# A change to a kernel

A Trainium2 kernel in Tile. Each change is traced through the code before it is run; then its result is given, and at the end why.

## The inputs

From the reference program:

~~~python
D_MODEL = 1024
BATCH = 1
SEQ = 1024
DEPTH = 2
N_META = 16
NORM_EPS = 1e-6
SSM_D_INNER = 2 * D_MODEL
SSM_HEAD_DIM = 64
SSM_HEADS = SSM_D_INNER // SSM_HEAD_DIM
SSM_GROUPS = 4
SSM_HEADS_PER_GROUP = SSM_HEADS // SSM_GROUPS
SSM_STATE = 128
SSM_CONV = 4
SSM_CHUNK = 256
SSM_CONV_DIM = SSM_D_INNER + 2 * SSM_GROUPS * SSM_STATE
SSM_IN_DIM = SSM_D_INNER + SSM_CONV_DIM + SSM_HEADS
SB_HEAD_DIM = 64
SB_HEADS = D_MODEL // SB_HEAD_DIM
SB_WIDTH = SB_HEADS * SB_HEAD_DIM
SB_Q_BLOCK = 128
D_FF = 256 * ((8 * D_MODEL // 3 + 255) // 256)
FFN_CONV = 3
kernel_name = 'hybrid_ssd_stickbreaking_yoco'
_drawn_inputs = setup_inputs
def setup_inputs(seed: int = 0) -> dict:
    key = jax.random.key(seed)
    ks = jax.random.split(key, 32)
    n_a = DEPTH // 2
    n_b = DEPTH - n_a
    f32 = jnp.float32
    def nrm(k, shape, scale):
        return jax.random.normal(k, shape, f32) * scale
    def gain(k, shape):
        return 1.0 + 0.02 * jax.random.normal(k, shape, f32)
    dt0 = jnp.exp(jax.random.uniform(ks[6], (n_a, SSM_HEADS), f32, np.log(1e-3), np.log(1e-1)))
    dt_bias = dt0 + jnp.log(-jnp.expm1(-dt0))
    return {
        'x': jax.random.normal(ks[0], (BATCH, SEQ, D_MODEL), f32),
        'meta_tokens': nrm(ks[1], (N_META, D_MODEL), 1.0),
        'ssd_norm': gain(ks[2], (n_a, D_MODEL)),
        'ssd_w_in': nrm(ks[3], (n_a, D_MODEL, SSM_IN_DIM), D_MODEL ** -0.5),
        'ssd_conv_w': nrm(ks[4], (n_a, SSM_CONV, SSM_CONV_DIM), SSM_CONV ** -0.5),
        'ssd_conv_b': nrm(ks[5], (n_a, SSM_CONV_DIM), 0.02),
        'ssd_dt_bias': dt_bias,
        'ssd_a_log': jnp.log(jax.random.uniform(ks[7], (n_a, SSM_HEADS), f32, 1.0, 16.0)),
        'ssd_d_skip': jax.random.uniform(ks[8], (n_a, SSM_HEADS), f32, 0.5, 1.5),
        'ssd_gate_norm': gain(ks[9], (n_a, SSM_D_INNER)),
        'ssd_w_out': nrm(ks[10], (n_a, SSM_D_INNER, D_MODEL), SSM_D_INNER ** -0.5),
        'kv_norm': gain(ks[11], (D_MODEL,)),
        'w_kv': nrm(ks[12], (D_MODEL, 2 * SB_WIDTH), D_MODEL ** -0.5),
        'sb_norm': gain(ks[13], (n_b, D_MODEL)),
        'sb_w_q': nrm(ks[14], (n_b, D_MODEL, SB_WIDTH), D_MODEL ** -0.5),
        'sb_w_o': nrm(ks[15], (n_b, SB_WIDTH, D_MODEL), SB_WIDTH ** -0.5),
        'ffn_norm': gain(ks[16], (DEPTH, D_MODEL)),
        'ffn_w_up': nrm(ks[17], (DEPTH, D_MODEL, 2 * D_FF), D_MODEL ** -0.5),
        'ffn_conv_w': nrm(ks[18], (DEPTH, FFN_CONV, 2 * D_FF), FFN_CONV ** -0.5),
        'ffn_conv_b': nrm(ks[19], (DEPTH, 2 * D_FF), 0.02),
        'ffn_w_down': nrm(ks[20], (DEPTH, D_FF, D_MODEL), D_FF ** -0.5),
        'final_norm': gain(ks[21], (D_MODEL,)),
    }
def setup_inputs(seed=0):
    import zlib
    import numpy as np
    out = dict(_drawn_inputs(seed))
    spreads = {}
    factors = {'ssd_gate_norm': 3.409,
     'kv_norm': 6.223,
     'sb_norm': 8.0,
     'ffn_norm': 3.678,
     'ffn_conv_b': 3.706,
     'final_norm': 2.754}
    for name, (base, spread) in spreads.items():
        noise = np.random.default_rng([zlib.crc32(name.encode()), seed]).standard_normal(out[name].shape)
        drawn = base * np.exp(spread * noise) if base else spread * noise
        out[name] = jnp.asarray(drawn.astype(out[name].dtype))
    for name, factor in factors.items():
        out[name] = (out[name] * factor).astype(out[name].dtype)
    return out
~~~

## The kernel

This version passes the check below. Parts that the changes do not touch are left out, as marked.

~~~python
from contextlib import ExitStack
from itertools import chain, cycle
import concourse.bass as bass
import concourse.tile as tile
from concourse import mybir
from concourse._compat import with_exitstack
F32 = mybir.dt.float32
F32R = mybir.dt.float32r
AF = mybir.ActivationFunctionType
ALU = mybir.AluOpType
P = 128
D = 1024
KD = D // P
META = 16
SEQ = 1024
L = META + SEQ
EPS = 1e-6
CB = 116
CH = [(c * CB, min(CB, L - c * CB)) for c in range(9)]
TT = [(0, 348), (348, 348), (696, 344)]
TW = 352
QW = 1056
HALO = 4
NQ = 28
NFT = 12
HB = 2
FW = 264
class Tokens:
    def __init__(self, at, lead):
        self.at, self.lead = at, lead
        self.n = L - at
        self.half, self.tile = self.n // 2, self.n // 4
        self.wide = [(t, self.tile) for t in (0, self.tile)] if self.half > 512 else [(0, self.half)]
    def span(self, j):
        a = self.lead if j == 0 else 0
        return self.tile * j - a, self.tile + a
    def part(self, x):
        a = self.lead if x == 0 else 0
        return self.half * x - a, self.half + a
FFN = Tokens(0, 0), Tokens(META, HB)
GROUPS = 4
GH = 8
HEADS = GROUPS * GH
DI = 2048
ST = 128
FF = 2816
KF = FF // P
PAIRS = 8
SMB, LGB = 3, 2
NPOOL = 3
DT0 = 0
LAG = 2
NW = 8
SUMS = ((6, 1), (3, 6), (7, 6), (3, 5), (5, 7)), ((4, 7), (2, 1))
LPOOL = ((2, 2), (2, 4), (2, 6), (2, 7))
ORD = ((0, 0), (1, 0), (0, 1), (1, 1), (0, 2), (1, 2))
XB, SQD = 9, (1, 4, 7)
SCALE = 0.125
SHARES = (3,) + 7 * (2,) + (1,), 3 * (4, 3, 3), 3 * (4, 3, 3), (3,) + 7 * (2,) + (3,)
PIECE = 256
_PAR = {}
# ... lines 62 to 69 left out
NPAR = _n
def pieces(eng, out, x, y, op):
    n = out.shape[1]
    size = 1
    for d in out.shape[2:]:
        size *= d
    step = max(1, PIECE // size)
    for a in range(0, n, step):
        c = slice(a, min(a + step, n))
        eng.tensor_tensor(out[:, c], x[:, c], y[:, c], op=op)
class Trunk:
    def __init__(self, ctx, tc, a):
        self.tc, self.nc, self.a = tc, tc.nc, a
        nc = self.nc
        self.cp = ctx.enter_context(tc.tile_pool(name="cp", bufs=1))
        self.qp = ctx.enter_context(tc.tile_pool(name="qp", bufs=NQ))
        self.tmps = ctx.enter_context(tc.tile_pool(name="up", bufs=8))
        self.wp = ctx.enter_context(tc.tile_pool(name="wp", bufs=3))
        self.mp = ctx.enter_context(tc.tile_pool(name="mp", bufs=2, space=bass.MemoryType.PSUM))
        self.sp = ctx.enter_context(tc.tile_pool(name="sp", bufs=SMB, space=bass.MemoryType.PSUM))
        self.dp = ctx.enter_context(tc.tile_pool(name="dp", bufs=1, space=bass.MemoryType.DRAM))
# ... lines 91 to 93 left out
    def nm(self, s):
        self.n += 1
        return f"{s}_{self.n}"
    def Q(self, s, dt=F32):
        return self.qp.tile([P, QW], dt, tag="Q", name=self.nm(s))
    def tmp(self, s):
        return self.tmps.tile([P, TW], F32, tag="U", name=self.nm(s))
    def mm(self, s="mm"):
        return self.mp.tile([P, 512], F32, tag="mm", name=self.nm(s))
    def sm(self, s="sm"):
        return self.sp.tile([P, 512], F32, tag="sm", name=self.nm(s))
    def lg(self, s="lg"):
        return self.sp.tile([P, 512], F32, tag="lg", name=self.nm(s), bufs=LGB)
    def ex(self, s="ex"):
        return self.sp.tile([P, 512], F32, tag="ex", name=self.nm(s), bufs=1)
    def small(self, s):
        return self.cp.tile([P, 4], F32, tag=s, name=self.nm(s), bufs=4)
    def par(self, name, i=0, w=1):
        o, _ = _PAR[name]
        return self.params[:, o + i : o + i + w]
    def consts(self):
        nc, cp = self.nc, self.cp
        self.params = cp.tile([P, NPAR], F32, tag="params", name="params")
        nc.gpsimd.dma_start(self.params, self.a["params"])
        self.ident = cp.tile([P, P], F32, tag="ident", name="ident")
# ... lines 119 to 121 left out
        self.one = cp.tile([P, 1], F32, tag="one", name="one")
        nc.vector.memset(self.one, 1.0)
        self.ones = cp.tile([P, P], F32, tag="ones", name="ones")
        nc.vector.memset(self.ones, 1.0)
        self.eps = cp.tile([P, 1], F32, tag="eps", name="eps")
        nc.vector.memset(self.eps, EPS)
        self.zero = cp.tile([P, HALO], F32, tag="zero", name="zero")
        nc.vector.memset(self.zero, 0.0)
        self.past = cp.tile([P, CB], F32, tag="past", name="past")
# ... lines 131 to 133 left out
    def load_w(self, src, n, gain=None, out=None):
        nc = self.nc
        w32 = self.wp.tile([P, 1024], F32, tag="w32", name=self.nm("w32"))
        nc.sync.dma_start(w32[:, :n], src)
        if gain is not None:
            v = w32[:, :n].rearrange("p (k c) -> p k c", k=KD)
            g = gain.unsqueeze(2).to_broadcast([P, KD, n // KD])
            pieces(nc.gpsimd, v, v, g, ALU.mult)
        wh, wl = out or [self.wp.tile([P, 1024], F32R, tag=t, name=self.nm(t)) for t in ("wh", "wl")]
        nc.scalar.activation(wh[:, :n], w32[:, :n], AF.Copy)
        pieces(nc.gpsimd, wl[:, :n], w32[:, :n], wh[:, :n].bitcast(F32), ALU.subtract)
        return wh, wl
    def mm3(self, out, wh, wl, uh, ul, first, last, joins=False):
        mm = self.nc.tensor.matmul
        mm(out, wh, uh, start=first, stop=False, skip_group_check=joins)
        mm(out, wh, ul, start=False, stop=False, skip_group_check=joins)
        mm(out, wl, uh, start=False, stop=last, skip_group_check=joins)
    def split(self, t, s, eng=None, tiles=TT):
        nc = self.nc
        hi, lo = self.Q(s + "h", F32R), self.Q(s + "l", F32R)
        for s0, n in tiles:
            c = slice(s0, s0 + n)
            nc.scalar.activation(hi[:, c], t[:, c], AF.Copy)
            (eng or nc.vector).tensor_tensor(lo[:, c], t[:, c], hi[:, c].bitcast(F32), op=ALU.subtract)
        return hi, lo
    def split_half(self, t, s):
        x, n = self.Q(s, F32R), t.shape[-1]
        hi, lo = x[:, :n], x[:, QW // 2 : QW // 2 + n]
        self.nc.scalar.activation(hi, t, AF.Copy)
        self.nc.vector.tensor_tensor(lo, t, hi.bitcast(F32), op=ALU.subtract)
        return hi, lo
    def ln_exp(self):
        self.tc.keep_in_program_order(self.nc.scalar.preload_act_table_set("natural_log_exp_and_others"))
# ... lines 167 to 212 left out
    def norm(self, h, j, u):
        s0, n = TT[j]
        if u is None:
            u = [(self.Q("uh", F32R), self.Q("ul", F32R)) for _ in range(KD)] + [self.rp.tile([P, QW], F32, tag="r", name=self.nm("r"))]
# ... lines 217 to 226 left out
    def scaled_project(self, w, u, j, q=None, bank=None):
        s0, n = TT[j]
        ps = self.project(w, u, j, 0, bank=bank)
        q = self.tmp("q") if q is None else q
        self.nc.vector.tensor_tensor(q[:, :n], ps[:, :n], u[KD][:, HALO + s0 : HALO + s0 + n], op=ALU.mult)
        return q
    def parts(self, t, u, s0, n, g, eng=None):
        nc = self.nc
        h, l = (x[:, HALO + s0 : HALO + s0 + n] for x in u)
        if g is None:
            nc.scalar.activation(h, t, AF.Copy)
            eng.tensor_tensor(l, t, h.bitcast(F32), op=ALU.subtract)
        else:
            nc.scalar.activation(h, t, AF.Copy, scale=g)
            nc.vector.scalar_tensor_tensor(l, t, g, h.bitcast(F32), op0=ALU.mult, op1=ALU.subtract)
    def project(self, w, u, j, halo, m=P, kb=KD, bank=None):
        s0, n = TT[j]
        ps = (bank or self.mm)("pj")
        o, e = HALO + s0 - halo, HALO + s0 + n
        for k in range(kb):
            hi, lo = u[k]
            self.mm3(ps[:m, : halo + n], w[0][:, k * m : k * m + m], w[1][:, k * m : k * m + m], hi[:, o:e], lo[:, o:e], k == 0, k == kb - 1)
        return ps
    def conv(self, ps, out, n, taps, halo, wcol, bcol, between=lambda: None):
        nc = self.nc
        o = halo - taps + 1
        nc.scalar.activation(out, ps[:, o : o + n], AF.Identity, scale=wcol(0), bias=bcol)
        between()
        for i in range(1, taps):
            nc.vector.scalar_tensor_tensor(out, ps[:, o + i : o + i + n], wcol(i), out, op0=ALU.mult, op1=ALU.add)
    def load_x(self, pool, mx):
        nc, a = self.nc, self.a
        H = HEADS
        ss = self.cp.tile([P, 9], F32, tag="ss0", name="ss0")
        nc.vector.memset(ss, 1.0)
        wdt = self.wp.tile([P, 1024], F32, tag="w32", name="wdt")
        self.ln_exp()
        d = self.dp.tile([KD, P, L], F32, tag="h0_d", name="h0_d")
        r9 = mx.tile([P, 3, 3], F32, tag="r9", name="r9")
        dt = self.ex("dtr")
        xs = []
        for c, (t0, n) in enumerate(CH):
            xt = pool.tile([P, D], F32, tag="x", name=self.nm("x"), bufs=XB)
# ... lines 270 to 283 left out
        def stream(j):
            s0, nn = TT[j]
            x3 = xs[3 * j : 3 * j + 3]
            for i in range(3):
                c = 3 * j + i
                n = CH[c][1]
                t = self.wp.tile([P, D], F32, tag="wl", name=self.nm("junk"))
# ... lines 291 to 324 left out
    def by_rows(self, eng, dst, src, n):
        m = n // 16 * 16
        for r in (slice(0, m), slice(m, n)):
            if r.start < r.stop:
                eng.dma_start(dst[r], src[r])
    def spill(self, rows, name):
        d = self.dp.tile([len(rows), P, L], F32, tag=name, name=name)
        for k, t in enumerate(rows):
            self.nc.gpsimd.dma_start(d[k], t[:, :L])
        return d
    def spill_tile(self, rows, d, s0, n):
        for k, t in enumerate(rows):
            self.nc.sync.dma_start(d[k, :, s0 : s0 + n], t[:, s0 : s0 + n])
    def fetch(self, src, s, t=None, front=0):
        t = self.Q(s) if t is None else t
        self.nc.sync.dma_start(t[:, front : front + L], src)
        if front:
            self.nc.gpsimd.tensor_copy(t[:, :front], self.zero[:, :front])
        return t
    def accumulate(self, h, f, s0, n, w, ks, front=0, bank=None, base=0):
        ps = (bank or (self.ex if f % 3 == 2 else self.mm))("acc")
        c, o = slice(s0 - base, s0 - base + n), slice(front + s0, front + s0 + n)
        for i, (hi, lo) in enumerate(ks):
            wh, wl = w(i, f)
            self.mm3(ps[:, :n], wh, wl, hi[:, c], lo[:, c], i == 0, i == len(ks) - 1)
        self.nc.vector.tensor_tensor(h[f][:, o], h[f][:, o], ps[:, :n], op=ALU.add)
    def dt_path(self, ps, r9, cp):
        nc, a = self.nc, self.a
        H, C = HEADS, 9 * HEADS
        heads = cp.tile([P, 2, H], F32, tag="heads", name="heads")
# ... lines 355 to 358 left out
        G = 3 * H
# ... lines 360 to 366 left out
        self.cols = cp.tile([P, 3, 9, H], F32, tag="cols", name="cols")
        R = slice(0, CB), slice(0, C)
# ... lines 369 to 394 left out
        self.cd = cp.tile([P, 9, H], F32, tag="cd", name="cd")
# ... lines 396 to 399 left out
        self.acs_d = self.dp.tile([9, H, CB], F32, tag="acs_d", name="acs_d")
        self.ea_d = self.dp.tile([9, H, CB], F32, tag="ea_d", name="ea_d")
# ... lines 402 to 412 left out
    def in_block(self, u, col, cv, out):
        nc = self.nc
        def tile(w, j):
            s0, n = TT[j]
            ps = self.project(w, u, j, HALO, bank=self.ex if j == 2 else None)
            t = out[0][:, s0 : s0 + n]
            self.conv(ps, t, n, 4, HALO, lambda i: self.par("ssd_conv_w", cv * 4 + i), self.par("ssd_conv_b", cv), self.settle)
            self.open.append(lambda: nc.scalar.activation(t, t, AF.Silu))
        return self.a["w_in"][col // P], tile
    def in_group(self, u, g, out):
        def block(col, cv):
            row = []
            src, tile = self.in_block(u, col, cv, row)
            def first(w, j):
                if j == 0:
                    row.append(self.Q("xbc"))
                    out.append(row[0])
                tile(w, j)
            return src, first
        return [block(DI + (4 * g + q) * P, 4 * g + q) for q in range(4)] + [
            block(2 * DI + g * P, 16 + g), block(2 * DI + (GROUPS + g) * P, 20 + g)]
# ... lines 434 to 437 left out
            def tile(w, j):
                s0, n = TT[j]
                ps = self.project(w, u, j, 0, bank=self.ex if j == 2 else None)
                z = self.tmp("z")
                nc.scalar.activation(z[:, :n], ps[:, :n], AF.Silu)
                self.settle()
                later(j, lambda: product(j, z))
            def product(j, z):
                s0, n = TT[j]
                xq = x[q][:, s0 : s0 + n]
                tt(xq, xq, z[:, :n], op=ALU.mult)
                self.open.append(lambda: square(j, z))
            def square(j, z):
                s0, n = TT[j]
                nc.scalar.activation(z[:, :n], x[q][:, s0 : s0 + n], AF.Square)
                if q == 0:
                    acc[j] = z
                elif q == 1:
                    nc.vector.scalar_tensor_tensor(acc[j][:, :n], acc[j][:, :n], EPS * (DI // GROUPS) / P, z[:, :n], op0=ALU.add, op1=ALU.add)
                else:
                    tt(acc[j][:, :n], acc[j][:, :n], z[:, :n], op=ALU.add)
            return self.a["w_in"][4 * g + q], tile
        return [block(q) for q in range(4)]
    def gate_norm(self, g, x, acc, j):
        s0, n = TT[j]
        if g < 3:
            ps, sums = self.sm("ms"), acc.pop(j)
            self.nc.tensor.matmul(ps[:, :n], self.ones, sums[:, :n], start=True, stop=True)
            self.nc.scalar.activation(sums[:1, :n], ps[:1, :n], AF.Copy)
            self.nc.sync.dma_start(self.ms_d[g : g + 1, s0 : s0 + n], sums[:1, :n])
            return
        r = self.rstd([acc.pop(j)], n, DI // GROUPS)
        for q in range(4):
            xq = x[q][:, s0 : s0 + n]
            self.nc.vector.scalar_tensor_tensor(xq, xq, self.par("gate_norm", 4 * g + q), r, op0=ALU.mult, op1=ALU.mult)
    def gate_factors(self):
        nc = self.nc
        m, k, width = 104, 10, DI // GROUPS
        gf = self.tmp("gf")
        s, y, b = (gf[:m, 3 * k * i : 3 * k * i + 3 * k] for i in range(3))
        view = lambda d: d.rearrange("g (p c) -> p g c", c=k)
        nc.sync.dma_start(s.rearrange("p (g c) -> p g c", c=k), view(self.ms_d))
        self.ln_exp()
        nc.scalar.activation(y, s, AF.Ln, scale=1.0 / width)
        nc.scalar.activation(y, y, AF.Exp, scale=-0.5)
        nc.vector.tensor_tensor(b, y, y, op=ALU.mult)
        nc.vector.scalar_tensor_tensor(b, b, -0.5 / width, s, op0=ALU.mult, op1=ALU.mult)
        nc.vector.scalar_tensor_tensor(y, b, 1.5, y, op0=ALU.add, op1=ALU.mult)
        nc.sync.dma_start(view(self.gr_d), y.rearrange("p (g c) -> p g c", c=k))
    def settle(self):
        todo, self.open = self.open, []
        for f in todo:
            f()
    def stream(self, blocks, w0=None):
        calls = {}
        todo = []
        for src, f in blocks:
            if isinstance(src, tuple):
                for j in range(3):
                    calls[3 * len(todo) + src[j]] = lambda f=f, j=j: f(j)
            else:
                todo.append((src, f))
        w = [w0 or self.load_w(todo[0][0], D)]
        for n in range(3 * len(todo)):
            i, j = divmod(n, 3)
            if j == 0:
                if i + 1 < len(todo):
                    w.append(self.load_w(todo[i + 1][0], D))
                cur = w.pop(0)
            if n in calls:
                calls.pop(n)()
            todo[i][1](cur, j)
            yield
        self.settle()
        for f in calls.values():
            f()
    def ssd_decays(self, g, ct, c, pool):
        nc = self.nc
        h0 = GH * g
        t0, n = CH[c]
        cc = 3 * (c % 3) + c // 3
        dk = pool.tile([P, 1024], F32, tag="D", name=self.nm("D"))
        dk = dk[:n, : GH * CB].rearrange("p (h l) -> p h l", h=GH)
        nc.sync.dma_start(dk, self.acs_d[c, h0 : h0 + GH].unsqueeze(0).to_broadcast([n, GH, CB]))
        dk = dk[:, :, :n]
        ce = None
        if c:
            ce = pool.tile([P, GH * CB], F32, tag="E", name=self.nm("E"), bufs=2)
            ce = ce.rearrange("p (h l) -> p h l", h=GH)
            nc.sync.dma_start(ce, self.ea_d[c, h0 : h0 + GH].unsqueeze(0).to_broadcast([P, GH, CB]))
            ce = ce[:, :, :n]
        yield dk, ce
        for i in range(GH):
            nc.vector.tensor_scalar(dk[:, i], dk[:, i], self.cols[:n, 1, cc, h0 + i : h0 + i + 1], 0.0, op0=ALU.subtract, op1=ALU.min)
        nc.scalar.activation(dk, dk, AF.Exp)
        yield
        if c:
            pieces(nc.gpsimd, ce, ce, ct[:, t0 : t0 + n].unsqueeze(1).to_broadcast([P, GH, n]), ALU.mult)
        yield
    def ssd_front(self, g, x, bt, ct, c, dk, pool):
        nc = self.nc
        h0 = GH * g
        tt = nc.vector.tensor_tensor
        t0, n = CH[c]
        cc = 3 * (c % 3) + c // 3
        e = t0 + n
        pcb = self.sm("cb")
        if c < 8:
            nc.tensor.transpose(pcb[:n, P : 2 * P], bt[:, t0:e], self.ident)
        nc.tensor.matmul(pcb[:n, :n], bt[:, t0:e], ct[:, t0:e], start=True, stop=True)
        px = self.lg("px")
        for q in range(4):
            nc.tensor.transpose(px[:n, q * P : q * P + P], x[q][:, t0:e], self.ident)
        px = px[:n].rearrange("p (h d) -> p h d", h=GH)
        bk = xde = None
        if c < 8:
            bk = pool.tile([P, P], F32, tag="bk", name=self.nm("bk"), bufs=2)
            nc.scalar.activation(bk[:n], pcb[:n, P : 2 * P], AF.Copy)
        cbm = pool.tile([P, CB], F32, tag="cbm", name=self.nm("cbm"), bufs=2)
        tt(cbm[:n, :n], pcb[:n, :n], self.past[:n, :n], op=ALU.mult)
        xdt = pool.tile([P, GH, 64], F32, tag="xdt", name=self.nm("xdt"), bufs=2)
        tt(xdt[:n], px, self.cols[:n, 0, cc, h0 : h0 + GH].unsqueeze(2).to_broadcast([n, GH, 64]), op=ALU.mult)
        tt(dk, dk, cbm[:n, :n].unsqueeze(1).to_broadcast([n, GH, n]), op=ALU.mult)
        if c < 8:
            xde = pool.tile([P, GH, 64], F32, tag="xde", name=self.nm("xde"), bufs=2)
            pieces(nc.gpsimd, xde[:n], xdt[:n], self.cols[:n, 2, cc, h0 : h0 + GH].unsqueeze(2).to_broadcast([n, GH, 64]), ALU.mult)
        return xdt, xde, bk
    def ssd_back(self, g, x, c, dk, ce, xdt, xde, bk, states, pool):
        nc = self.nc
        h0 = GH * g
        t0, n = CH[c]
        cc = 3 * (c % 3) + c // 3
        e = t0 + n
        state, new = states
        if c < 8:
            ps = self.lg("S")
            nc.tensor.matmul(ps, bk[:n], xde[:n].rearrange("p h d -> p (h d)"), start=True, stop=True)
            psv = ps.rearrange("p (h d) -> p h d", h=GH)
            if c == 0:
                new = pool.tile([P, GH, 64], F32, tag="state", name=self.nm("state"), bufs=2)
                nc.scalar.activation(new, psv, AF.Copy)
            else:
                nc.vector.tensor_tensor(new, new, psv, op=ALU.add)
        py = self.sm("y")
        for i in range(GH):
            q, r = i // 2, 64 * (i % 2)
            y = py[r : r + 64, q * CB : q * CB + n]
            nc.tensor.matmul(y, xdt[:n, i, :], dk[:, i, :], start=True, stop=c == 0)
            if c:
                nc.tensor.matmul(y, state[:, i, :], ce[:, i, :], start=False, stop=True)
        for q in range(4):
            nc.vector.scalar_tensor_tensor(x[q][:, t0:e], x[q][:, t0:e], self.par("d_skip", 4 * g + q),
                                           py[:, q * CB : q * CB + n], op0=ALU.mult, op1=ALU.add)
        scaled = None
        if c < 7:
            scaled = pool.tile([P, GH, 64], F32, tag="state", name=self.nm("state"), bufs=2)
            cn = 3 * ((c + 1) % 3) + (c + 1) // 3
            pieces(nc.gpsimd, scaled, new, self.cd[:, cn, h0 : h0 + GH].unsqueeze(2).to_broadcast([P, GH, 64]), ALU.mult)
        return new, scaled
    def mixer(self, mx):
        with self.tc.tile_pool(name="start", bufs=3) as pool:
            hd, u, *dt = self.load_x(pool, mx)
            dt = self.dt_path(*dt, mx)
        with self.tc.tile_pool(name="ssd", bufs=3) as pool:
            yd, rows = [None] * 4, [[] for _ in range(4)]
            accs = [{} for _ in range(4)]
            done, waiting = [], []
            self.ms_d, self.gr_d = (self.dp.tile([3, L], F32, tag=t, name=t) for t in ("ms_d", "gr_d"))
            def later(j, f):
                if 3 * j + 2 < len(done):
                    f()
                else:
                    waiting.append((j, f))
            def gate(g):
                def norm(j):
                    if j == 0 and g < 3:
                        yd[g] = self.spill(rows[g][:4], f"y{g}_d")
                    self.gate_norm(g, rows[g], accs[g], j)
                return self.gate_group(u, g, rows[g], accs[g], later if g == 3 else lambda j, f: f()) + [((1, 2, 3), norm)]
            into = lambda g: self.in_group(u, g, rows[g])
            blocks = into(1) + gate(0) + into(2) + gate(1) + into(3) + gate(2) + gate(3)
            for n, _ in enumerate(self.stream(into(0))):
                if n % 3 == 2:
                    next(dt, None)
                if n == 14:
                    w0 = self.load_w(blocks[0][0], D)
            work = self.stream(blocks, w0)
            E = mybir.EngineType
            with self.tc.manual_schedule(engines={E.PE, E.DVE, E.Activation, E.Pool}):
                ahead = self.ssd_decays(0, rows[0][5], 0, pool)
                dk, ce = next(ahead)
                for g in range(GROUPS):
                    *x, bt, ct = rows[g]
                    share, given = SHARES[g], 0
                    state = None, None
                    for c in range(9):
                        if g == c == 0:
                            next(work)
                            given = 1
                        for _ in ahead:
                            pass
                        begun = False
                        ops = self.ssd_front(g, x, bt, ct, c, dk, pool)
                        now = dk, ce
                        for _ in range(sum(share[: c + 1]) - given):
                            next(work)
                            if not begun:
                                begun = True
                                nxt = (g, ct, c + 1) if c < 8 else (g + 1, rows[g + 1][5], 0) if g < 3 else None
                                ahead = self.ssd_decays(*nxt, pool) if nxt else iter([(None, None)])
                                dk, ce = next(ahead)
                            else:
                                next(ahead, None)
                            given += 1
                        state = self.ssd_back(g, x, c, *now, *ops, state, pool)
                        if g == 3:
                            done.append(c)
                            todo, waiting[:] = waiting[:], []
                            for w in todo:
                                later(*w)
                next(work)
                self.gate_factors()
                y0 = self.fetch_y(yd[0])
                r = [self.tmp("r0") for _ in TT]
                for t, (s0, n) in zip(r, TT):
                    self.nc.sync.dma_start(t[:, :n], self.gr_d[0:1, s0 : s0 + n].to_broadcast([P, n]))
                y0 = y0, [self.Q("yh", F32R) for _ in y0]
                for j, _ in enumerate(work):
                    if j < 3:
                        self.split_y(0, *y0, j, r[j])
        return hd, rows[3][:4], yd, list(zip(y0[1], y0[0]))
    def fetch_y(self, d):
        y = [self.Q("y", F32R) for _ in range(4)]
        for q in range(4):
            self.nc.sync.dma_start(y[q][:, :L].bitcast(F32), d[q])
        return y
    def split_y(self, g, y, hi, j, r):
        nc = self.nc
        s0, n = TT[j]
        for q in range(4):
            lo, h, t = y[q][:, s0 : s0 + n], hi[q][:, s0 : s0 + n], self.tmp("t")[:, :n]
            nc.vector.scalar_tensor_tensor(t, lo.bitcast(F32), self.par("gate_norm", 4 * g + q), r[:, :n], op0=ALU.mult, op1=ALU.mult)
            nc.scalar.activation(h, t, AF.Copy)
            nc.vector.tensor_tensor(lo, t, h.bitcast(F32), op=ALU.subtract)
    def out_proj(self, hd, y3, yd, ops, pool):
        a = self.a
        h = [None] * KD
        banks = cycle((self.mm, self.lg, self.ex, self.mm, self.lg))
        for g in range(3):
            if g:
                r = self.rp.tile([P, QW], F32, tag="r", name=self.nm("r"))
                self.nc.sync.dma_start(r[:, :L], self.gr_d[g : g + 1].to_broadcast([P, L]))
                y = self.fetch_y(yd[g])
                hi = [self.Q("yh", F32R) for _ in y]
                for j, (s0, n) in enumerate(TT):
                    self.split_y(g, y, hi, j, r[:, s0 : s0 + n])
                ops = list(zip(hi, y))
            for f in range(KD):
                w = self.load_w(a["w_out_f"][g, f], 4 * P)
                if g == 0:
                    h[f] = self.fetch(hd[f], "h", front=HB)
                for s0, n in TT:
                    self.accumulate(h, f, s0, n, lambda i, f: (w[0][:, i * P : i * P + P], w[1][:, i * P : i * P + P]), ops, HB, next(banks))
        half = lambda x: [self.split_half(y3[q][:, L // 2 * x : L // 2 * (x + 1)], "y") for q in range(4)]
        first = half(0)
        ws = [self.load_wd(a["w_out"][12 + i], i < 2) for i in range(4)]
        return self.enter_ffn(0, h, [(ws, lambda: first), (ws, lambda: half(1))], pool)
    def load_wd(self, src, row):
        return self.load_w(src, D, out=[self.Q("w", F32R) for _ in range(2)] if row else None)
    def enter_ffn(self, layer, h, last, pool):
        nc, g = self.nc, FFN[layer]
        FN, S = g.tile, g.half
        r = self.rp.tile([P, QW], F32, tag="r", name=self.nm("r"))
        if not g.lead:
            nc.gpsimd.tensor_copy(r[:, :HB], self.zero[:, :HB])
        d = self.dp.tile([KD, P, g.n], F32, tag=f"hm{layer}", name=f"hm{layer}")
        banks = cycle((self.mm, self.lg, self.ex, self.mm, self.lg))
        ms, made = {}, {}
        def operands(x):
            made[x] = last[x][0], last[x][1]()
        def tile(j, work):
            ws, ops = made[j // 2]
            ms[j] = self.sm("ms")
            for f in range(KD):
                self.accumulate(h, f, *g.span(j), lambda i, f: (ws[i][0][:, f * P : f * P + P], ws[i][1][:, f * P : f * P + P]), ops, HB, next(banks), g.part(j // 2)[0])
                self.square_row(ms[j], h, f, *g.span(j))
                next(work, None)
        def factors(j):
            s0, n = g.span(j)
            c = r[:, HB + s0 : HB + s0 + n]
            b, ps = self.tmp("y")[:, :n], ms.pop(j)[:, :n]
            if j % 2 == 0:
                self.ln_exp()
            nc.scalar.activation(c, ps, AF.Ln, scale=1.0 / D, bias=self.eps)
            nc.scalar.activation(c, c, AF.Exp, scale=-0.5)
            nc.vector.tensor_tensor(b, c, c, op=ALU.mult)
            nc.vector.scalar_tensor_tensor(b, ps, EPS * D, b, op0=ALU.add, op1=ALU.mult)
            nc.vector.tensor_scalar(b, b, -0.5 / D, 1.5, op0=ALU.mult, op1=ALU.add)
            nc.vector.tensor_tensor(c, c, b, op=ALU.mult)
        def rest():
            forms.append(form_tiles())
            yield from self.forms(layer, h, r, 1, forms[1], pool)
        def form_tiles():
            out = {}
            def own(i):
                hl = self.Q("bh", F32R), self.Q("bl", F32R)
                out[i] = [tuple(x[:, k * FW : k * FW + HB + FN] for x in hl) for k in range(KD // 2)]
            def wide():
                wide = [(self.Q("bh", F32R), self.Q("bl", F32R)) for _ in range(KD // 4)]
                for x in wide[1]:
                    nc.gpsimd.memset(x.bitcast(F32)[:, HB + 2 * FN : 2 * FW], 0.0)
                both = [tuple(x[:, k % 2 * 2 * FW : k % 2 * 2 * FW + HB + 2 * FN] for x in wide[k // 2]) for k in range(KD // 2)]
                out[1] = [tuple(x[:, : HB + FN] for x in hl) for hl in both]
                out[5] = [tuple(x[:, FN :] for x in hl) for hl in both]
                return both
            return out, own, wide
        def store(x):
            for k in range(KD):
                nc.sync.dma_start(d[k, :, S * x : S * (x + 1)], h[k][:, HB + S * x : HB + S * (x + 1)])
        w0 = self.up_weights(layer, 0, pool)
        ws0 = next(w0)
        operands(0)
        for j in (0, 1):
            tile(j, iter(()))
            if j == 0:
                operands(1)
            factors(j)
        store(0)
        forms = [form_tiles()]
        work = self.forms(layer, h, r, 0, forms[0], pool)
        for j in (2, 3):
            tile(j, work)
            factors(j)
        store(1)
        for _ in work:
            pass
        return d, ws0 + next(w0), forms, rest()
    def square_row(self, ms, h, f, s0, n):
        q = self.tmp("sq")[:, :n]
        self.nc.scalar.activation(q, h[f][:, HB + s0 : HB + s0 + n], AF.Square)
        self.nc.tensor.matmul(ms[:, :n], self.ones, q, start=f == 0, stop=f == KD - 1, skip_group_check=True)
    def ft(self, pool, s="ft"):
        return pool.tile([P, FW], F32, tag="ft", name=self.nm(s), bufs=NFT)
    def forms(self, layer, h, r, t, tiles, pool):
        nc, gain, FN = self.nc, f"ffn_norm{layer}", FFN[layer].tile
        N, N2 = HB + FN, HB + 2 * FN
        K = range(KD // 2)
        out, own, wide = tiles
        s = slice(2 * FN * t, 2 * FN * t + N2)
        new = slice(s.start + HB * t, s.stop)
        b1, b2 = [h[k][:, s] for k in K], [h[k + KD // 2][:, s] for k in K]
        b11, b12, b21, b22 = [[b[:, c] for b in rows] for rows in (b1, b2) for c in (slice(0, N), slice(FN, N2))]
        def product(ks):
            for k in ks:
                nc.vector.scalar_tensor_tensor(h[k][:, new], h[k][:, new], self.par(gain, k), r[:, new], op0=ALU.mult, op1=ALU.mult)
        def parts(hls, xs):
            for hl, x in zip(hls, xs):
                nc.scalar.activation(hl[0], x, AF.Copy)
                nc.vector.tensor_tensor(hl[1], x, hl[0].bitcast(F32), op=ALU.subtract)
        def form(i, xs):
            own(i)
            parts(out[i], xs)
        def minus(xs, ys, place=None):
            place = place or [self.ft(pool)[:, :N] for _ in K]
            for o, x, y in zip(place, xs, ys):
                nc.vector.tensor_tensor(o, x, y, op=ALU.subtract)
            return place
        product(K)
        yield
        form(0, b11)
        yield
        product(range(KD // 2, KD))
        yield
        t1 = minus(b12, b11)
        t2 = minus(b22, t1)
        yield
        form(2, t2)
        yield
        form(3, t1)
        yield
        parts(wide(), b2)
        yield
        t3 = minus(b22, b12)
        form(4, t3)
        yield
        form(6, minus(b21, t2, t2))
        yield
    def up_weights(self, layer, b, pool):
        nc, a = self.nc, self.a
        H = D // 2
        tt = lambda out, x, y, op: pieces(nc.gpsimd, out, x, y, op)
        g, v = (self.wp.tile([P, 1024], F32, tag="w32", name=self.nm("w32")) for _ in range(2))
        nc.sync.dma_start(g, a["w_up"][layer, b])
        nc.sync.dma_start(v, a["w_up"][layer, KF + b])
        x, y = (pool.tile([P, QW], F32, tag="x32", name=self.nm("x32"), bufs=2) for _ in range(2))
        def parts(t, n, own):
            p, tags = (pool, ("fh", "fl")) if own else (self.wp, ("wh", "wl"))
            hi, lo = (p.tile([P, 1024], F32R, tag=tag, name=self.nm(tag)) for tag in tags)
            nc.scalar.activation(hi[:, :n], t, AF.Copy)
            tt(lo[:, :n], t, hi[:, :n].bitcast(F32), op=ALU.subtract)
            return hi, lo
        f1 = parts(g, D, False)
        tt(x[:, :H], v[:, :H], v[:, H:], op=ALU.add)
        tt(x[:, H:D], x[:, :H], g[:, :H], op=ALU.subtract)
        f2 = parts(x[:, :D], D, True)
        tt(y[:, :H], g[:, :H], v[:, :H], op=ALU.subtract)
        tt(y[:, H:D], g[:, H:], x[:, H:D], op=ALU.subtract)
        f3 = parts(y[:, :D], D, True)
        yield [(*f1, 0), (*f1, H), (*f2, H), (*f2, 0), (*f3, 0), (*f3, H)]
        f4 = parts(v[:, H:], H, False)
        yield [(*f4, 0)]
    def up(self, layer, w0, forms, rest, pool):
        nc = self.nc
        tt = nc.vector.tensor_tensor
        FN = FFN[layer].tile
        N = HB + FN
        cw, cb = f"ffn_conv_w{layer}", f"ffn_conv_b{layer}"
        d = self.dp.tile([KF, P, FFN[layer].n], F32, tag=f"g{layer}", name=f"g{layer}")
        def block(b, t, w):
            def product(i, ps, start=True):
                wh, wl, c0 = w[i]
                for k in range(KD // 2):
                    c = slice(c0 + k * P, c0 + k * P + P)
                    self.mm3(ps[:, :N], wh[:, c], wl[:, c], *forms[t][0][i][k], start and k == 0, k == KD // 2 - 1, not start)
                return ps
            def conv(x, i, c):
                o = self.tmp("c")
                self.conv(x, o[:, :FN], FN, 3, HB, lambda q: self.par(cw, (KF * i + b) * 3 + q), self.par(cb, KF * i + b))
                if i == 0:
                    nc.scalar.activation(o[:, :FN], o[:, :FN], AF.Silu)
                return o
            def done(g, v, j):
                self.last_up = tt(g[:, :FN], g[:, :FN], v[:, :FN], op=ALU.mult)
                nc.sync.dma_start(d[b, :, FN * j : FN * j + FN], g[:, :FN])
            def copy(ps):
                s = self.ft(pool)
                nc.scalar.activation(s[:, :N], ps[:, :N], AF.Copy)
                return s
# ... lines 876 to 882 left out
            yield
            z = product(3, (self.ex if next(turn) else self.lg)("p"))
            p5 = copy(z)
            add(z, z, u2)
# ... lines 887 to 898 left out
        for b in range(KF):
# ... lines 900 to 904 left out
            else:
                next(rest)
                for _ in s:
                    next(rest, None)
                for _ in chain(rest, t):
                    pass
        return d
    def down(self, layer, gd, hd, pool, after, each=None):
        nc, a = self.nc, self.a
        FN, S, H = FFN[layer].tile, FFN[layer].half, D // 2
# ... lines 915 to 917 left out
        ADD, SUB = ALU.add, ALU.subtract
        half = lambda j: slice(S - S * j, 2 * S - S * j)
        def behind(ins, other, reason):
            nosync = mybir.DependencyInfo(mybir.DependencyClass.NoSync, mybir.DependencyReason.DATA)
            self.tc.add_manual_dep(ins.ins, other.ins.name, nosync, reason=reason)
        lows = []
        def behind_low(ins, n):
            if len(lows) >= n:
                behind(ins, lows[-n], "behind the low part in front")
        def pair(t, w):
            return t[:, : 2 * w].rearrange("p (q c) -> p q c", q=2)
        class Set:
            def __init__(me, s):
                me.k, me.b, me.w = 2 * s, {}, {}
                me.tags = iter([(pool, "fh"), (pool, "fl"), (pool, "fh"), (pool, "fl")] if s % 2 else [(self.wp, "w32"), (pool, "x32"), (self.wp, "w32"), (self.wp, "w32")])
            def load_g(me, i, j):
                me.b[i, j] = pair(self.Q("b"), QW // 2)[:, :, :S]
                nc.sync.dma_start(me.b[i, j], gd[NW * i + me.k : NW * i + me.k + 2, :, half(j)].rearrange("q p c -> p q c"))
            def load_w(me, j, i):
                p, tag = next(me.tags)
                t = p.tile([P, QW if tag == "x32" else 1024], F32, tag=tag, name=self.nm("w"))[:, :D]
                nc.sync.dma_start(t.rearrange("p (q c) -> p q c", q=2), a["w_down"][layer, NW * i + me.k : NW * i + me.k + 2, :, H * j : H * j + H].rearrange("q p c -> p q c"))
                me.w[j, i] = t
            def operands(me, i):
# ... lines 942 to 954 left out
                wh, wl = (self.wp.tile([P, 1024], F32R, tag=z, name=self.nm(z)) for z in ("wh", "wl"))
# ... lines 956 to 961 left out
        def part(ps, op, f, t, first):
            gh, gl, wh, wl = op
            for q in range(2):
                s0, n = wide[t]
                c, e = slice(q * H + f * P, q * H + f * P + P), slice(s0, s0 + n)
                self.mm3(ps[:, :n], wh[:, c], wl[:, c], gh[:, q, e], gl[:, q, e], first and q == 0, not first and q == 1)
        def sums():
            for todo in SUMS:
                for f in range(4):
                    for x, y in todo:
                        behind(tt(acc[x, f], acc[x, f], acc[y, f], op=ADD), self.last_add, "behind the products")
                        yield
        PRODUCTS = 1, 2, 7, 6, 5, 3, 4
        FIRST = ("g", 0, 0), ("w", 0, 0), ("g", 1, 0), ("w", 0, 1), ("g", 1, 1), ("g", 0, 1), ("w", 1, 0), ("w", 1, 1)
        NEXT = {5: FIRST[:2], 3: FIRST[2:4] + FIRST[6:7], 4: FIRST[4:6] + FIRST[7:]}
        rounds = [[Set(s) for s in (r, r + 1)] for r in range(0, NW // 2, 2)]
        def load(sets, what):
            for kind, i, j in what:
                for x in sets:
                    (x.load_g if kind == "g" else x.load_w)(i, j)
# ... lines 982 to 991 left out
        def add(i, f, t, ps, first):
            s0, n = wide[t]
            x = acc[i, f][:, s0 : s0 + n]
            if first and i in (1, 5, 6, 7):
                nc.scalar.activation(x, ps[:, :n], AF.Copy)
            else:
                self.last_add = tt(x, x, ps[:, :n], op=ADD)
        rows = range(2 * NW, KF)
        ws, us = [], {}
        def weights(b, hi, lo):
            w32 = self.wp.tile([P, 1024], F32, tag="w32", name=self.nm("w32"))
            nc.sync.dma_start(w32, a["w_down"][layer, b])
            nc.scalar.activation(hi, w32, AF.Copy)
            pt(lo, w32, hi.bitcast(F32), op=SUB)
            ws.append((hi, lo))
        def tokens(x):
            us[x] = []
            for b in rows:
                t = self.Q("g", F32R)
                hi, lo = t[:, :S], t[:, QW // 2 : QW // 2 + S]
                nc.sync.dma_start(lo.bitcast(F32), gd[b, :, S * x : S * x + S])
                nc.scalar.activation(hi, lo.bitcast(F32), AF.Copy)
                low = tt(lo, lo.bitcast(F32), hi.bitcast(F32), op=SUB)
                if x:
                    behind(low, self.last_add, "behind the first tile")
                us[x].append((hi, lo))
        own = lambda: (pool.tile([P, 1024], F32R, tag=z, name=self.nm(z)) for z in ("fh", "fl"))
        common = lambda: (self.wp.tile([P, 1024], F32R, tag=z, name=self.nm(z)) for z in ("wh", "wl"))
        plan = [(r, i, x) for r in range(len(rounds)) for i in PRODUCTS for x in range(2)]
        made = {}
        def make(n):
            if n < len(plan):
                r, i, x = plan[n]
                made[n] = rounds[r][x].operands(i)
                if r + 1 < len(rounds) and i in NEXT:
                    load([rounds[r + 1][x]], NEXT[i])
        make(0)
        for m in range(0, len(plan), 2):
# ... lines 1030 to 1040 left out
            for x in range(2):
# ... lines 1042 to 1044 left out
                if last and i == 4 and not x:
                    tokens(0)
                    weights(rows[1], *own())
                    weights(rows[2], *(pool.tile([P, QW], F32R, tag="x32", name=self.nm(z))[:, :D] for z in ("wh", "wl")))
# ... lines 1049 to 1058 left out
        banks = cycle((self.mm, self.mm, self.ex, self.lg, self.lg))
        res, work = None, sums()
        for j in range(4):
            out = h if j > 1 else h[:4] + h22
# ... lines 1063 to 1067 left out
            for f in range(KD):
                if j == 0:
                    self.last_add = tt(out[f][:, :FN], out[f][:, :FN], wide_first[f][:, :FN], op=ADD)
                else:
                    self.accumulate(out, f, FN * j, FN, lambda i, f: (ws[i][0][:, f * P : f * P + P], ws[i][1][:, f * P : f * P + P]), us[j // 2], bank=next(banks), base=S * (j // 2))
                for _ in range(2 if j == 0 else 1):
                    next(work, None)
                if j == 3 and each:
                    each(h, f)
# ... lines 1077 to 1084 left out
    def heads(self, u, p, pool):
        nc, a = self.nc, self.a
        class Pair:
            def __init__(me):
                me.w, me.qd, me.ps = {}, {}, {}
                me.late, me.old = [], []
            def load(me, kind):
# ... lines 1092 to 1097 left out
                w32 = self.wp.tile([P, 1024], F32, tag="w32", name=self.nm("w32"))
                nc.sync.dma_start(w32, src)
                if kind == "v":
                    me.v = pool.tile([P, 9, P], F32, tag="v", name=self.nm("v"), bufs=2)
                def scale():
                    v = w32.rearrange("p (k c) -> p k c", k=KD)
                    pieces(nc.gpsimd, v, v, self.par(gain, 0, KD).unsqueeze(2).to_broadcast([P, KD, P]), ALU.mult)
                def parts():
                    me.w[kind] = wh, wl = [self.wp.tile([P, 1024], F32R, tag=t, name=self.nm(t)) for t in ("wh", "wl")]
                    nc.scalar.activation(wh, w32, AF.Copy)
                    pieces(nc.gpsimd, wl, w32, wh.bitcast(F32), ALU.subtract)
                def some(k0):
                    if k0 == 0:
                        me.w[kind] = [self.wp.tile([P, 1024], F32R, tag=t, name=self.nm(t)) for t in ("wh", "wl")]
                    for k in range(k0, k0 + KD // 2):
                        w, wh, wl = (t[:, k * P : k * P + P] for t in (w32, *me.w[kind]))
                        g = self.par(gain, k)
                        nc.scalar.activation(wh, w, AF.Copy, scale=g)
                        nc.vector.scalar_tensor_tensor(wl, w, g, wh.bitcast(F32), op0=ALU.mult, op1=ALU.subtract)
# ... lines 1117 to 1138 left out
            def key(me, j, t):
                s0, n = TT[j]
                c = slice(s0, s0 + n)
                lo, x, y = self.tmp("klo"), *me.ks
                nc.scalar.activation(x[:, c], t[:, :n], AF.Copy)
                nc.vector.tensor_tensor(lo[:, :n].bitcast(F32R), t[:, :n], x[:, c].bitcast(F32), op=ALU.subtract)
                nc.sync.dma_start(y[64:, c].bitcast(F32), x[64:, c].bitcast(F32))
                nc.sync.dma_start(y[:64, c].bitcast(F32), lo[64:, :n])
                nc.sync.dma_start(x[64:, c].bitcast(F32), lo[:64, :n])
            def stack(me, j, q):
                n = TT[j][1]
                out = []
                for a, own in enumerate((slice(0, 64), slice(64, P))):
                    t = self.Q("qs", F32R) if j else pool.tile([P, 2 * TW], F32R, tag="qs", name=self.nm("qs"), bufs=2)
# ... lines 1153 to 1161 left out
            def place(me):
                todo, me.old, me.late = me.old, me.late, []
                for j, t in todo:
                    v = me.v
                    pv = self.sm("pv")
                    for i in range(3):
                        m = CH[3 * j + i][1]
                        nc.tensor.transpose(pv[:m, i * P : i * P + P], t[:, i * CB : i * CB + m], self.ident)
                    for x, y, m in ((0, 3, CB),) if j < 2 else ((0, 2, CB), (2, 3, CH[8][1])):
                        nc.vector.tensor_tensor(v[:m, 3 * j + x : 3 * j + y], pv[:m, x * P : y * P].rearrange("p (c d) -> p c d", d=P),
                                                self.rt[0][:m, 3 * j + x : 3 * j + y].unsqueeze(2).to_broadcast([m, y - x, P]), op=ALU.mult)
        return Pair()
    def token_factors(self, r, pool):
        nc = self.nc
        self.rt = [pool.tile([P, 9], F32, tag=f"rt{x}", name=self.nm("rt"), bufs=1) for x in range(3)]
        for j, (s0, _) in enumerate(TT):
            ps = self.sm("rt")
            for i in range(3):
                m = CH[3 * j + i][1]
                nc.tensor.transpose(ps[:m, i * P : i * P + P], r[:, HALO + s0 + i * CB : HALO + s0 + i * CB + m], self.ident)
            for x, y, m in ((0, 3, CB),) if j < 2 else ((0, 2, CB), (2, 3, CH[8][1])):
                src = ps[:m, : 3 * P].rearrange("p (c d) -> p c d", d=P)[:, x:y, 0]
                for t, scale in zip(self.rt, (1.0, SCALE, -SCALE)):
                    nc.vector.tensor_scalar(t[:m, 3 * j + x : 3 * j + y], src, scale, None, op0=ALU.mult)
    def weigh(self, i, jj, qd, ks, prev, pool):
# ... lines 1187 to 1192 left out
        for a in range(2):
            kp = pool.tile([P, TW], F32, tag="kp", name=self.nm("kp"), bufs=6)
            bt = pool.tile([P, TW], F32, tag="bt", name=self.nm("bt"), bufs=8)
# ... lines 1196 to 1227 left out
    def values(self, p, i, wt, v, o, od):
        nc = self.nc
        t0, nt = CH[i]
        j, c0 = i // 3, (i % 3) * CB
        po = self.ex("po")
        for x, c in enumerate(c for jj in range(j, -1, -1) for c in range(3 * jj, min(3 * jj + 3, i + 1))):
            for a in range(2):
                nc.tensor.matmul(po[64 * a : 64 * a + 64, :nt], v[: CH[c][1], c, 64 * a : 64 * a + 64], wt[a][: CH[c][1], c, :nt], start=x == 0, stop=x == i)
        nc.scalar.activation(o[:, c0 : c0 + nt], po[:, :nt], AF.Copy)
        if i % 3 == 2:
            nc.scalar.dma_start(od[p, :, TT[j][0] : t0 + nt], o[:, : TT[j][1]])
    def attention(self, u, pool):
        od = self.dp.tile([PAIRS, P, L], F32, tag="o_d", name="o_d")
# ... lines 1241 to 1300 left out
        at, n = g.at - g.lead, g.n + g.lead
        def fetch(src, s):
            t = self.Q(s)
            self.nc.sync.dma_start(t[:, :n], src[:, at:])
            return t
        def part(p, x):
            s0, m = g.part(x)
            t = self.Q("o")[:, :m]
            self.nc.sync.dma_start(t, od[p, :, g.at + s0 : g.at + s0 + m])
            return self.split_half(t, "o")
        tiles = [(n // 3 * i, n // 3) for i in range(3)]
# ... lines 1312 to 1322 left out
    def finish(self, h, j):
        if j == 0:
            self.gfin = self.wp.tile([P, D], F32, tag="w32", name="gfin")
            self.nc.sync.dma_start(self.gfin, self.a["final_norm"].to_broadcast([P, D]))
        for i in {0: (0, 1), 1: (2,)}.get(j, ()):
            self.finish_tokens(h, [(t, P) for t in range(FFN[1].tile * i, FFN[1].tile * (i + 1), P)])
# ... lines 1329 to 1351 left out
    def finish_last(self):
        nc = self.nc
        FN = FFN[1].tile
# ... lines 1355 to 1395 left out
    def run(self, ctx):
        tc = self.tc
        with tc.tile_pool(name="mx", bufs=1) as mx:
            hd, y3, yd, y0 = self.mixer(mx)
        self.rp = ctx.enter_context(tc.tile_pool(name="rp", bufs=1))
        with tc.tile_pool(name="ff0", bufs=2) as pool:
            d, *forms = self.out_proj(hd, y3, yd, y0, pool)
            g = self.up(0, *forms, pool)
            h1 = self.dp.tile([KD, P, L], F32, tag="h1_d", name="h1_d")
            def to_attention(h, j, u):
                if j == 1:
                    self.first_key = self.load_w(self.a["w_kv"][0], D, self.par("kv_norm", 0, KD))
                u = self.norm(h, j, u)
                self.spill_tile(h, h1, *TT[j])
                return u
            u = self.down(0, g, d, pool, to_attention)
        with tc.tile_pool(name="att", bufs=2) as pool:
            E = mybir.EngineType
            with tc.manual_schedule(engines={E.PE, E.DVE, E.Activation, E.Pool}):
                od = self.attention(u, pool)
        with tc.tile_pool(name="ff1", bufs=2) as pool:
# ... lines 1417 to 1420 left out
def trunk_kernel(ctx: ExitStack, tc: tile.TileContext, a):
    Trunk(ctx, tc, a).run(ctx)
def _layout(i):
    import numpy as np
    def cols(v):
        return np.ascontiguousarray(v.reshape(-1, P).T)
    def conv(w):
        return np.ascontiguousarray(w.reshape(w.shape[0], -1, P).transpose(2, 1, 0)).reshape(P, -1)
    def blocks(w):
        k, f = w.shape
        return np.ascontiguousarray(w.reshape(k // P, P, f // P, P).transpose(2, 1, 0, 3)).reshape(f // P, P, -1)
# ... lines 1432 to 1457 left out
def kernel(**inputs):
    import numpy as np
    import concourse.bacc as bacc
    from concourse.bass_utils import run_bass_kernel_spmd
    arrays = _layout({k: np.asarray(v) for k, v in inputs.items()})
    nc = bacc.Bacc("TRN2", target_bir_lowering=False, num_devices=1)
    a = {k: nc.dram_tensor(f"in_{k}", v.shape, mybir.dt.from_np(v.dtype), kind="ExternalInput").ap() for k, v in arrays.items()}
    a["out"] = nc.dram_tensor("out_0", (SEQ, D), F32, kind="ExternalOutput").ap()
    with tile.TileContext(nc, schedule_with_timeline_sim=True) as tc:
        trunk_kernel(tc, a)
    r = run_bass_kernel_spmd(nc, [{f"in_{k}": v for k, v in arrays.items()}], core_ids=[0])
    return r.results[0]["out_0"].reshape(1, SEQ, D)
~~~

## The check

Each version is built for the chip and then run in the instruction-level simulator with its race detector on. The run must end, and the outputs must be finite and agree with the reference within bounds. A version can fail by a data race, a semaphore race, a deadlock, NaN or inf, wrong values, a read of memory that it has not written, or a refusal by the build. The simulator fills memory that was never written with NaN and refuses most reads of bytes that still belong to an earlier tile. Tile gives a tile its slot at its first write; tiles of one tag take their slots in the order in which the code first writes them, while other ready work may be reordered; a deadlock over slots is found when the kernel is built.

## Change 1, to the kernel above

~~~diff
--- before.py
+++ after.py
@@ -655,9 +655,9 @@
                             todo, waiting[:] = waiting[:], []
                             for w in todo:
                                 later(*w)
-                next(work)
+                            if c == 7:
+                                y0 = self.fetch_y(yd[0])
                 self.gate_factors()
-                y0 = self.fetch_y(yd[0])
                 r = [self.tmp("r0") for _ in TT]
                 for t, (s0, n) in zip(r, TT):
                     self.nc.sync.dma_start(t[:, :n], self.gr_d[0:1, s0 : s0 + n].to_broadcast([P, n]))
~~~

### Trace

1. The diff, in order.
   - After the `for g` loop, `next(work)` is removed. It ran one stream trip: a projection, a "U" tile `z`, and a `settle()`.
   - Inside `if g == 3`, `if c == 7: y0 = self.fetch_y(yd[0])` is added: four "Q" tiles (28 slots) loaded from DRAM on sync.
   - The old `fetch_y` line after `gate_factors()` is removed. That call, the three `r0` "U" tiles (8 slots) and the `yh` Q tiles stay.

2. Trip count. `blocks` holds 6+4+6+4+6+4+4 = 34 weight blocks, so n runs 0 to 101. `SHARES` sums to 18+30+30+20 = 98, with the first `next(work)` covered by `given = 1`. The loops thus run n = 0..97. Formerly the extra call ran n = 98 and `enumerate(work)` had three trips; now it has four, and `if j < 3` still runs `split_y` for j = 0, 1, 2. No trip is lost.

3. Is `ms_d` complete before `gate_factors`? gate(2) ends at block 30, so `calls` hold its norms at n = 91, 92, 93, and all three run by c = 7. Rows 0 and 1 come earlier. The source is written, so this closes.

4. Is `yd[0]` set when `fetch_y` reads it at c = 7 of g = 3? gate(0) ends at block 10, so its spill is at n = 31, in phase g = 1. It is set, and the DRAM tile dependency orders the load behind the spill.

5. Q slots at c = 7. `u` takes 16 (line 214's form of eight pairs; `load_x` is partly left out, so 16 is taken from that form) and `rows[3]` takes 6, making 22. `rows[2]` x is spilled at n = 91, in c = 6. Four y tiles give 26. The four `yh` come after c = 8, when `bt` and `ct` have had their last reads: 16+4+4+4 = 28. That fits the 28 slots, as the old order did.

6. Question: do the 8 "U" slots still suffice with `gate_factors` and `r0` ahead of n = 98? In phase 3, n = 78..94 are done by c = 7, and c = 8 runs 95, 96, 97. gate(3) is q0 at 90-92, q1 at 93-95, q2 at 96-98, q3 at 99-101.
   - `later` runs a product at once if `3 * j + 2 < len(done)`. For j = 2 that needs 9 entries, so `z` of n = 92 and n = 95 sit in `waiting` until c = 8 is appended.
   - That flush calls `product`, which only does `self.open.append(lambda: square(j, z))`.
   - n = 97 (q2, j1) has `len(done)` 8, so its product ran after its own `settle()`, and its square is also still open.
   - n = 96's square was emitted by n = 97's `settle()`, so that tile is released.

7. Live U tiles after c = 8: `acc[0]`, `acc[1]`, z(q0,j2), z(q1,j2), z(q2,j1), which is five. The first two last until the final `gate_norm`; the other three have reads still sitting in `self.open`.

8. Old order. n = 98 takes a sixth slot, then its `settle()` emits the three squares and frees z(q1,j2) and z(q2,j1). This leaves acc 0-2 and z(q2,j2): four. `gf` makes 5, gives its slot back once the `gr_d` store is done, and with the three r it is 7. n = 99 brings 8, its settle frees one, and `split_y`'s `t` makes 8. The budget was exactly met.

9. New order. Five live, `gf` makes 6 and gives its slot back once the `gr_d` store is done, which all three r loads wait for; the three r then make 8. Eight are held: five z and three r. Then n = 98 runs `z = self.tmp("z")` and `nc.scalar.activation(z[:, :n], ps[:, :n], AF.Silu)`, needing a ninth slot.

10. Can one free up first? The r tiles are read only in `split_y`, which follows n = 98. z(q1,j2) and z(q2,j1) end with their squares and adds, but those are emitted by `self.settle()` on the line after the Silu. The squares are Activation instructions, and the region is under `manual_schedule` with `E.Activation`, so the code's order stands; the Trainium skill's PSUM page also gives ScalarE a strict FIFO queue. The Silu waits for a slot that only later Activation work releases. The r tiles cannot yield either, since first writes of tag U follow code order and theirs come before `z`. The cycle is closed.

11. Remaining places: `fetch_y` loads are plain fp32 DMAs into bitcast tiles, legal on sync, and wait only on earlier work. Lines 434-437 of `gate_group` are left out, but the `tile` and `product` bodies are printed in full.

12. Weighing: the Q move holds and the trip count holds. The removed `next(work)` also carried the `settle()` that freed two U slots before `r0` took three. The shortage is fixed by counts, not timing, so a slot deadlock at build is the forecast.

Verdict before the run: it deadlocks (chance of passing: 5 in 100).

### Result

The version deadlocked.

~~~text
DeadlockException: Deadlock detected!
Tile wh_847_6965 (needed by I-6967, InstActivation from kernel.py::143) is waiting for a slot of tag 'wh' of pool 'wp' (bufs=3); all of that tag's slots are held by wh_791_6528, wh_833_6861, wh_840_6913.
Tile z_807_6660 (needed by I-6661, InstActivation from kernel.py::442) is waiting for a slot of tag 'U' of pool 'up' (bufs=8); all of that tag's slots are held by r0_799_6625, r0_800_6626, r0_801_6627, z_741_6170, z_753_6267, z_758_6304, z_789_6522, z_796_6588.
Tile w32_867_7119 (needed by I-7120, InstDMACopy from kernel.py::137) is waiting for a slot of tag 'w32' of pool 'wp' (bufs=3); all of that tag's slots are held by w32_846_6963, w32_853_7015, w32_860_7067.
Tile r_957_7729 (needed by I-7730, InstDMACopy from kernel.py::689) is waiting for a slot of tag 'r' of pool 'rp' (bufs=1); all of that tag's slots are held by r_888_7275.
Tile pj_824_6776 (needed by I-6777, InstMatmult from kernel.py::148) is waiting for a slot of tag 'ex' of pool 'sp' (bufs=1); all of that tag's slots are held by pj_806_6635.
If the tiles on a line above must be live at the same time, raise bufs= for their tag or give some of them another tag.
  line 1466, in kernel: with tile.TileContext(nc, schedule_with_timeline_sim=True) as tc:
~~~

## Trying a fix

Steps 7, 9 and 10 found it: z_807 needs tag U's ninth slot, held by r0_799 to r0_801 and five z tiles. Removing `next(work)` set it off. Restoring that call before `gate_factors()` supplies the `settle()` that frees two tiles; the early `fetch_y` stays.

~~~diff
--- before.py
+++ after.py
@@ -658,4 +658,5 @@
                             if c == 7:
                                 y0 = self.fetch_y(yd[0])
+                next(work)
                 self.gate_factors()
                 r = [self.tmp("r0") for _ in TT]
~~~

The restored trip takes its U slot before `gf` and the three `r0` tiles, and its `settle()` emits the pending squares, so step 8's count of exactly eight returns. Three trips remain for `split_y`. The risk is tag Q: with `u` taken as 16, the early fetch makes 26, and the `yh` tiles reach 28 after `bt` and `ct` end. The spill of `yd[0]` precedes the fetch, so a pass is likely. Chance of passing: 91 in 100.

The patched version passed the check.

The run confirms that restoring `next(work)` before `gate_factors()` removes the deadlock while the fetch of `yd[0]` stays at c = 7; the patched version was not run on a chip. It cures the fault for the check. It gives up one part of the change, the removal of that call, which had moved the trip behind the `r0` tiles. By the code's counts, the call would also fit between `gate_factors()` and the `r0` tiles. The run prints no peak for tag Q or tag U.

## Why change 1 failed

The rule that decides the case is stated with the check: a tile gets its slot at its first write, and tiles of one tag are first written in code order. A later trip therefore cannot overtake the `r0` tiles for a slot. The deferred squares cannot free one first either: `manual_schedule` keeps Activation in the code's order, and they stand behind that trip's Silu. Before the change, the trip between the loop and `gate_factors()` protected these lines: its `settle()` emitted the deferred squares while slots were still free.

On a chip. The build stops while the instructions are being ordered, so no program exists and nothing reaches a chip.

The trace in hindsight. Steps 7 to 10 decided it, and the message's line for tag U lists five z tiles and three `r0` tiles, as they count. The passing run of the patched version bears out the early fetch, which step 5 held to fit.

Two steps are false in a detail. Step 6 says `product`, "which only does `self.open.append(lambda: square(j, z))`"; it first runs `tt(xq, xq, z[:, :n], op=ALU.mult)`. The tile count is unaffected.

Step 5 cites line 214 for the eight pairs, but by the marked line numbers line 214 is `s0, n = TT[j]` in `norm`, and the pairs stand at line 216. Its 16 slots for `u` rest on that form because `load_x` is partly left out; neither run contradicts them.

To carry over. When a change moves tile allocations ahead of a generator trip, count the tag's live tiles including those whose last reads are deferred in a list, and check whether the trip's own first write comes before the call that emits those reads, on an engine that is kept in the code's order.
